# A change to a kernel

A Trainium2 kernel in raw Bass. Each change is traced through the code before it is run; then its result is given, and at the end why.

## The inputs

From the reference program:

~~~python
D_MODEL = 1024
BATCH = 1
SEQ = 512
DEPTH = 2
N_MIXERS = 3
BLOCK = 128
ROPE_THETA = 500000.0
ROPE_FRAC = 4
EPS = 1e-6
NEG_INF = -1e30
A_HEADS = 8
A_QK_DIM = 128
A_ROPE_DIM = A_QK_DIM // ROPE_FRAC
A_NOPE_DIM = A_QK_DIM - A_ROPE_DIM
A_V_DIM = 128
A_KV_RANK = 256
IDX_HEADS = 16
IDX_DIM = 64
TOPK_MAX = 256
B_HEADS = 16
B_KV_HEADS = 4
B_HEAD_DIM = 64
B_WINDOW = 128
C_HEADS = 8
C_HEAD_DIM = 128
C_BRANCHES = ((128, 1), (512, 4), (2048, 16))
MEM_LEN = 256
MEM_HEADS = 4
MEM_HEAD_DIM = 64
MEM_WIDTH = MEM_HEADS * MEM_HEAD_DIM
D_FF = 2816
CONV_WIDTH = 3
MIX_WIDTH = 1024
OUT_IN = MIX_WIDTH + MEM_WIDTH
A_SPLITS = (A_HEADS * A_QK_DIM, A_KV_RANK, A_ROPE_DIM, IDX_HEADS * IDX_DIM, IDX_DIM, IDX_HEADS, MEM_WIDTH)
B_SPLITS = (B_HEADS * B_HEAD_DIM, B_KV_HEADS * B_HEAD_DIM, B_KV_HEADS * B_HEAD_DIM, MEM_WIDTH)
C_SPLITS = (C_HEADS * C_HEAD_DIM, C_HEADS * C_HEAD_DIM, C_HEADS * C_HEAD_DIM, MEM_WIDTH)
N_A = len(range(0, DEPTH, N_MIXERS))
EXPAND = 2
def setup_inputs(seed=0):
    out = dict(first_inputs(seed))
    for name, value in second_inputs(seed + 1).items():
        if name != "x":
            out[name + "_2"] = value
    return out
def setup_inputs(seed=0):
    import zlib
    import numpy as np
    out = dict(_drawn_inputs(seed))
    spreads = {}
    factors = {'g_mem': 8.0,
     'a_kv_norm': 6.797,
     'b_sinks': 5.94,
     'f_conv_b': 2.875,
     'a_norm_2': 5.295,
     'kv_norm_2': 64.0,
     'cmp_pos_k_2': 58.858,
     'cmp_pos_v_2': 30.176,
     'b_norm_2': 64.0,
     'final_norm_2': 29.799,
     'g_ffn': 3.87}
    for name, (base, spread) in spreads.items():
        noise = np.random.default_rng([zlib.crc32(name.encode()), seed]).standard_normal(out[name].shape)
        drawn = base * np.exp(spread * noise) if base else spread * noise
        out[name] = __import__('jax').numpy.asarray(drawn.astype(out[name].dtype))
    for name, factor in factors.items():
        out[name] = (out[name] * factor).astype(out[name].dtype)
    return out
~~~

## The kernel

This version passes the check below. Parts that the changes do not touch are left out, as marked.

~~~python
import concourse.bass as bass
from concourse import mybir
from contextlib import ExitStack
P = 128
S = 512
D = 1024
DT = D // P
NB = S // P
CB = 8
CW = CB * P
MEM = 256
FT = 2816 // P
# ... lines 13 to 16 left out
EPS = 1e-6
NEG = -1e30
TAKEN = -3e38
TOPK = 128
NCMP = 32
# ... lines 22 to 30 left out
CH, NCHUNKS = {}, 0
for _name, _count in STAGES:
    CH[_name] = NCHUNKS
# ... lines 34 to 37 left out
         ("nkv_w", 4), ("gates", 1), ("nz", 8), ("nq", 8), ("nout", 8)]
TL, _t = {}, 0
# ... lines 40 to 46 stand in the diff
    RP[_name] = _t
    _t += _count
NORMS = [("amix", 8), ("mem", 8), ("ckv", 2), ("affn", 8), ("bmix", 8), ("bffn", 8), ("conv", 8), ("final1", 8),
         ("kv2", 8), ("q2", 8), ("final2", 8)]
# ... lines 51 to 57 stand in the diff
QUEUE = [name for name in SUMMED if name not in BEHIND]
# ... lines 59 to 66 stand in the diff
TN, _t = {}, 0
for _name, _count in TURNS:
    TN[_name] = _t
# ... lines 70 to 75 left out
        self.name, self.tiles, self.chunks, self.dv, self.scale = name, tiles, chunks, dv, scale
        self.units = [(hh, b, branch) for branch in branches for hh, b in units]
# ... lines 78 to 89 left out
        hh, b, _ = self.units[u]
        return b * (P // self.dv) + hh
    def keys(self, j):
        _, b, branch = self.units[j]
# ... lines 94 to 101 left out
IDX_SCORES = 8 * len(IDX_UNITS)
def _attentions():
    made, score, unit, tile, done = {}, IDX_SCORES, 0, 0, 0
    pair = [(hh, b) for hh in range(2) for b in range(NB)]
    for name, tiles, units, branches, chunks, dv, dim, out0 in (
# ... lines 107 to 112 left out
        score, unit, tile, done = score + n, unit + n, tile + tiles, done + tiles * len(branches)
    return made
# ... lines 115 to 127 stand in the diff
    NCONST += _count
SHUF128 = [(i + 16) % 32 for i in range(32)]
SHUF64 = [(i + 8) % 16 if i < 16 else i for i in range(32)]
class At:
    def __init__(self, base, i=0, per=0):
        assert per % 2 == 0
        self.v = base + i * per if per else base
        self.par = base % 2
        self.half = base // 2 + i * (per // 2) if per else base // 2
        self.args = (base, i, per)
    def __add__(self, k):
        return At(self.args[0] + k, *self.args[1:])
# ... lines 140 to 150 left out
    def begin(self, i, per):
        self.shift, self.at = i * per, self.n
    def end(self, per, trips):
        assert self.n - self.at == per, (self.n - self.at, per)
        self.n, self.shift = self.at + per * trips, 0
def build(nc, wstream, xin, memin, posin, vecin, cstin, tab2in, out):
# ... lines 157 to 160 left out
    def put(name, cols, dt=f32, at=None):
        if at is None:
            at, place[0] = place[0], place[0] + -(-4 * cols // 32) * 32
            assert place[0] <= nc.sbuf_top, (name, place[0] - nc.sbuf_top)
        return nc.alloc_sbuf_tensor_at(name, [P, cols], dt, offset=at)
    xT = put("xT", DT * S)
# ... lines 167 to 169 left out
    KB = 1024
# ... lines 171 to 177 left out
    qs, qn = put("qs", 2 * S, at=sc0 + 18 * KB), put("qn", 2 * S, at=sc0 + 22 * KB)
    vraw, ysb = put("vraw", S, at=sc0 + 26 * KB), put("ysb", S, at=sc0 + 28 * KB)
    om = put("om", S, at=sc0 + 26 * KB)
    ktmp = put("ktmp", 2 * S, at=sc0 + 4 * KB)
# ... lines 182 to 185 left out
    sq, hf = put("sq", 2 * S, at=sc0 + 12 * KB), put("hf", 4 * S, at=sc0 + 16 * KB)
    fr, zr, fac2 = put("fr", S, at=sc0 + 6 * KB), put("zr", S, at=sc0 + 26 * KB), put("fac2", S, at=sc0 + 28 * KB)
    kvf = put("kvf", 2 * S, at=sc0 + 24 * KB)
    g0 = place[0]
# ... lines 190 to 199 stand in the diff
    widx = put("widx", NB * 16)
    nsink = put("nsink", 16)
    spare = put("spare", 8)
# ... lines 203 to 206 left out
    a_k, a_v = put("a_k", 2 * S, at=g0 + 20 * KB), put("a_v", 2 * S, at=g0 + 24 * KB)
    c_hi, c_lo = put("c_hi", 2 * S, f32r, at=g0 + 28 * KB), put("c_lo", 2 * S, f32r, at=g0 + 32 * KB)
    kidx, tab128 = put("kidx", 2 * S, at=g0 + 36 * KB), put("tab128", 2 * S, at=g0 + 40 * KB)
    bias_a, score = put("bias_a", 3 * S, at=g1 + 20 * KB), put("score", 3 * S, at=g1 + 26 * KB)
    mem_k0, mem_v0 = put("mem_k0", 4 * MEM, at=g1 + 32 * KB), put("mem_v0", 2 * MEM, at=g1 + 36 * KB)
    ckv = put("ckv", 2 * S, at=g1 + 38 * KB)
    posi, posf = put("posi", S, i32, at=g1 + 8 * KB), put("posf", S, at=g1 + 10 * KB)
    ang, turns = put("ang", S, at=g1 + 12 * KB), put("turns", S, at=g1 + 14 * KB)
# ... lines 215 to 224 left out
    hidf = [put("hidf_k", 2 * P, at=g1 + 38 * KB), put("hidf_v", 2 * P, at=g1 + 43 * KB)]
    hid_hi, hid_lo = put("hid_hi", 4 * P, f32r, at=g1 + 39 * KB), put("hid_lo", 4 * P, f32r, at=g1 + 41 * KB)
# ... lines 227 to 233 stand in the diff
    def V(name, k=0):
        return vec[:, VC[name] + k:VC[name] + k + 1]
# ... lines 236 to 238 left out
    def C(name, k=0, n=1):
        return cst[:, CC[name] + k:CC[name] + k + n]
    def causal(b):
# ... lines 242 to 244 left out
    MX, NEGM = range(2)
    def of_pass(tile, g, r, n=1):
        return tile[:, (g % 2) * 8 + r:(g % 2) * 8 + r + n]
    with ExitStack() as ctx:
# ... lines 249 to 252 left out
        pj = [bank("pj0"), bank("pj1")]
        ps = [bank("ps0"), bank("ps1")]
        pt = [bank("pt0"), bank("pt1")]
        po = [bank("po0"), bank("po1")]
        px = po[1]
        ld = {n: sem(f"loaded_{n}") for n in ("mem", "vec", "cst", "pos", "tab2")}
        x_loaded = [sem(f"x_loaded{k}") for k in range(DT // 2)]
# ... lines 260 to 262 left out
        chunk_used = sem("chunk_used")
        pj_free = [sem("pj_free0"), sem("pj_free1")]
        setup = sem("setup")
        x_ready = sem("x_ready")
        sq_ready, sq_used = sem("sq_ready"), sem("sq_used")
        var_ready, rs_ready = sem("var_ready"), sem("rs_ready")
# ... lines 269 to 275 left out
        rest_summed, rest_used = sem("rest_summed"), sem("rest_used")
        hf_ready, hhi_ready = sem("hf_ready"), sem("hhi_ready")
        h_ready = [sem("h_ready0"), sem("h_ready1")]
# ... lines 279 to 286 left out
        roped = sem("roped")
        v_turned = sem("v_turned")
# ... lines 289 to 294 left out
        dve_step = sem("dve_step")
# ... lines 296 to 301 left out
        def all_normed(eng, name):
            for m in (-2, -1):
                eng.wait_ge(*normed(name, dict(NORMS)[name] + m))
# ... lines 305 to 310 stand in the diff
                if m in (0, 4):
# ... lines 312 to 318 stand in the diff
                for par in range(2):
                    c = At(par, i, 2)
                    sp.wait_ge(lo_ready, c.v + 1)
                    sp.dma_start(raw[:, par * CW:(par + 1) * CW],
                                 wstream[ds(c.v, 1), :, :].rearrange("a p c -> p (a c)")).then_inc(chunk_loaded[par], 16)
            for m in range(0, DT, 2):
                sp.wait_ge(*normed("final2", m + 1))
                here = slice(m * S, (m + 2) * S)
                sp.dma_start(out[:, here], xT[:, here]).then_inc(stored, 16)
            sp.wait_ge(stored, 16 * DT // 2)
        NORM = {
# ... lines 330 to 333 left out
            "kv2": (xT, S, "kv_norm", 0, h_hi, h_lo), "q2": (xT, S, "b_norm", 0, h_hi, h_lo),
# ... lines 335 to 341 stand in the diff
            def last(m):
                return (OT * (m + 1) - 1) // CB
            return range(last(j - 1) + 1 if j else 0, last(j) + 1)
        def sl(start, n):
            return slice(start, start + n) if isinstance(start, int) else ds(start, n)
        def attention_tiles(eng, ph, tile, links=None, per=0):
# ... lines 348 to 381 left out
            return ph.name in ("aq", "bq") or ph.name == "nq" and not (isinstance(i, int) and j >= ph.tiles - 2)
        def query_at(ph, i, j):
            if ph.name == "amem":
                return query_at(ATT["aq"], i, j + ATT["aq"].tiles)
# ... lines 386 to 396 left out
        @block.gpsimd
# ... lines 398 to 405 stand in the diff
                    pool.wait_ge(sq_ready, SQBASE[name] + m + 1)
                    if m > 1:
                        pool.wait_ge(rest_summed, (DT - 1) * k + m - 1)
                    before = sq[:, 0:S] if m == 1 else ssum[:, :]
                    nc.gpsimd.tensor_tensor(ssum[:, :], before, sq[:, (m % 2) * S:(m % 2 + 1) * S],
                                            ALU.add).then_inc(rest_summed, 1)
                    if name == "final1":
# ... lines 413 to 416 left out
                        nc.gpsimd.tensor_tensor(gsum[:, :], before, gsq[:, (m % 2) * S:(m % 2 + 1) * S],
# ... lines 418 to 437 stand in the diff
                here = slice(c.par * CW, (c.par + 1) * CW)
                nc.gpsimd.tensor_tensor(w_lo[:, here], raw[:, here], w_hi[:, here].bitcast(f32),
                                        ALU.subtract).then_inc(lo_ready, 1)
# ... lines 441 to 503 left out
        def _(act):
            act.sem_inc(sq_used, 2)
            def split_hi(c):
                if isinstance(c.v, int) and c.v >= NCHUNKS:
                    return
                act.wait_ge(chunk_loaded[c.par], c.half * 16 + 16)
                act.wait_ge(chunk_used, c.v + 1)
                nc.scalar.activation(w_hi[:, c.par * CW:(c.par + 1) * CW], raw[:, c.par * CW:(c.par + 1) * CW],
                                     ACT.Copy).then_inc(hi_ready, 1)
            def take(dst, t, c, n=S, func=ACT.Copy, scale=1.0, rows=slice(0, P)):
                act.wait_ge(chunk_used, c.v + 3)
                nc.scalar.activation(dst, pj[t.par][rows, 0:n], func, scale=scale).then_inc(pj_free[t.par], 1)
            def squares(name, waits):
                src, n, _, _, _, _ = NORM[name]
                for m in range(dict(NORMS)[name]):
                    sem_, value = waits(m)
                    act.wait_ge(sem_, value)
                    act.wait_ge(sq_used, USED[name] + m + 1)
# ... lines 522 to 536 stand in the diff
                for m in range(dict(NORMS)[name]):
                    s = HFBASE[name] + m
                    act.wait_ge(hf_ready, s + 1)
                    nc.scalar.activation(hi[:, m * n:(m + 1) * n], hf[:, (s % 4) * S:(s % 4) * S + n],
                                         ACT.Copy).then_inc(hhi_ready, 1)
            def turn(t, c, number, dst, src, n=S, func=ACT.Copy, scale=1.0, taken=False):
                if not taken:
                    take(vraw[:, 0:n], t, c, n)
                act.wait_ge(v_turned, number + 1)
                return nc.scalar.activation(dst, src, func, scale=scale)
            def bank3(number, lo, n):
                return pt[number % 2][:, :].rearrange("p (b c) -> p b c", b=NB)[:, :, lo:lo + n]
# ... lines 549 to 687 left out
            def tables(k):
                tab = (tab64, tab128)[k]
# ... lines 690 to 720 stand in the diff
                take(qn[:, j % 2 * S:(j % 2 + 1) * S], t, c)
            def idx_tile(i, j, more):
                t = i * 2 + j
                for u, (hh, b) in enumerate(IDX_UNITS):
                    s = t * len(IDX_UNITS) + u
                    w = (b + 1) * P
                    act.wait_ge(score_done, s + 1)
                    act.wait_ge(idx_added, s + 1)
                    nc.scalar.activation(s_sb[:, (u % 2) * S:(u % 2) * S + w], ps[u % 2][:, 0:w],
                                         ACT.Relu).then_inc(score_taken, 1)
                    if u == 4 and more:
# ... lines 732 to 745 stand in the diff
                take(ckv[:, k * S:(k + 1) * S], t, c)
            tk = TL["ckv"]
            squares("ckv", lambda m: (pj_free[(tk + m) % 2], (tk + m) // 2 + 2))
            number = TN["memv"]
            for l in range(2):
                for k in range(4):
                    c, t = At(CH["mem"] + 4 * l + k), At(TL["mem"] + 4 * l + k)
                    split_hi(c + 2)
                    if k < 2:
# ... lines 755 to 765 stand in the diff
            attention("amem")
# ... lines 767 to 769 left out
            for k in range(2):
                c, t = At(CH["bfront"] + k), At(TL["bfront"] + k)
                split_hi(c + 2)
                act.wait_ge(roped, RP["bk"] + k + 1)
# ... lines 774 to 864 left out
        def _(dve):
# ... lines 866 to 875 left out
            def split_lo(c):
                if isinstance(c.v, int) and c.v >= NCHUNKS:
                    return
                dve.wait_ge(hi_ready, c.v + 1)
                here = slice(c.par * CW, (c.par + 1) * CW)
                nc.vector.tensor_tensor(w_lo[:, here], raw[:, here], w_hi[:, here].bitcast(f32),
                                        ALU.subtract).then_inc(lo_ready, 1)
            def complete(c):
                dve.wait_ge(chunk_used, c.v + 3)
            def means(name):
# ... lines 886 to 893 left out
                if name == "ckv":
# ... lines 895 to 899 left out
                    nc.vector.tensor_scalar(v4[:, 0:NB], vg[:, 0:NB], EPS, None, ALU.add).then_inc(var_ready, 1)
                    return
                for b in range(blocks):
                    last = nc.vector.tensor_scalar(v4[:, b:b + 1], sum_banks(name)[b][:, 0:1], 1.0 / (k * P), EPS,
                                                   ALU.mult, ALU.add)
                last.then_inc(var_ready, 1)
            def norm(name):
# ... lines 907 to 919 stand in the diff
                dve.wait_ge(fac_ready, SPREADS.index(name) + 1)
            def scaled(name, dst, t, n=S):
                nc.vector.tensor_tensor(dst, pj[t.par][:, 0:n], fac[name][:, 0:n], ALU.mult).then_inc(pj_free[t.par], 1)
# ... lines 923 to 947 left out
                def low(m):
                    if m % 2 == 0 or name == "ckv":
                        s = HFBASE[name] + m
                        dve.wait_ge(hhi_ready, SBASE[q] + m + 1)
                        here = slice(m * n, (m + 1) * n)
                        nc.vector.tensor_tensor(lo[:, here], hf[:, (s % 4) * S:(s % 4) * S + n], hi[:, here].bitcast(f32),
                                                ALU.subtract).then_inc(h_ready[m % 2], 1)
# ... lines 955 to 972 left out
            def rope(dst, src, tab, mask, t):
                rope_start(dst, src, tab, mask, t)
                return rope_end(dst, tab)
# ... lines 976 to 988 left out
            def query(ph, i, j, half):
# ... lines 990 to 994 left out
                tab, mask = {"aq": (tab128, SHUF128), "bq": (tab_b, SHUF64), "nq": (tab64, SHUF64)}[ph.name]
                if half == 0:
                    rope_start(dst, src, tab, mask, t)
                else:
                    rope_end(dst, tab).then_inc(roped, 1)
# ... lines 1000 to 1003 left out
            def bias(ph, u):
                _, b, branch = ph.units[u]
# ... lines 1006 to 1012 stand in the diff
                    return C("cmp", b * NCMP, NCMP)
                return causal(b)
            def maximum(ph, i, j, u):
# ... lines 1016 to 1022 left out
                dve.wait_ge(score_done, s + 1)
# ... lines 1024 to 1030 stand in the diff
                if ph.name == "bq":
                    h = (i * 2 + j) * 2 + ph.units[u][0]
# ... lines 1033 to 1079 left out
            def tile(ph, i, j):
                for u in range(ph.n):
# ... lines 1082 to 1090 left out
                    if last and p == 0:
                        if v == ph.at_gate and ph.name == "nq":
                            gate_output(ph, *last[:2])
                        if v == ph.at_lo:
                            output_lo(ph, *last[:2])
# ... lines 1096 to 1101 stand in the diff
                for part in range(0 if begun else 2):
                    query(ph, 0, 0, part)
# ... lines 1104 to 1108 left out
                end = ph.tiles - 1
# ... lines 1110 to 1147 left out
            def feed_forward(l):
                up, base = CH[f"up{l}"], TL[f"up{l}"]
                name = ("affn", "bffn")[l]
                def gated(i, n):
# ... lines 1152 to 1156 left out
                    link(nc.vector.tensor_scalar(fa[:, :], fr[:, :], w[2], VD("f_conv_b", i + (l * FT + n)), ALU.mult, ALU.add))
# ... lines 1158 to 1171 left out
                    nc.vector.tensor_tensor(G_lo[:, sl((i + n) * S, S)], fc[:, :], G_hi[:, sl((i + n) * S, S)].bitcast(f32),
                                            ALU.subtract).then_inc(g_ready, 1)
# ... lines 1174 to 1178 left out
                    link.begin(i, 3)
                    gated(i, 1)
# ... lines 1181 to 1192 stand in the diff
                link(nc.vector.tensor_scalar(ang[:, :], ang[:, :], 3.1415925, -3.1415925, ALU.min, ALU.max))
                link(nc.vector.scalar_tensor_tensor(out=turns[:, :], in0=ang[:, :], scalar=-1.0, in1=ang[:, :],
                                                    op0=ALU.mult, op1=ALU.max))
                nc.vector.tensor_scalar(turns[:, :], turns[:, :], -1.0, TWO_PI / 4, ALU.mult,
                                        ALU.add).then_inc(angle_ready, 1)
# ... lines 1198 to 1204 stand in the diff
                    link.mark(nc.vector.tensor_tensor(dst[:, here], src[:, here], fac[name][:, :], ALU.mult))
                link.catch()
            dve.wait_ge(ld["vec"], 16)
# ... lines 1208 to 1223 stand in the diff
            nc.vector.tensor_scalar(rsm[:, 0:NB], rsa[:, 0:NB], ATT["amem"].scale, None, ALU.mult)
            sines(0)
# ... lines 1226 to 1249 stand in the diff
                if half == 0:
                    rope_start(dst, qn[:, par * S:(par + 1) * S], tab_a, SHUF64, At(TL["idx"] + j, i, 2))
                else:
                    rope_end(dst, tab_a).then_inc(roped, 1)
            def idx_tile(i, j, more):
                t = i * 2 + j
                for u, (hh, b) in enumerate(IDX_UNITS):
# ... lines 1257 to 1261 left out
                    nc.vector.scalar_tensor_tensor(out=here, in0=s_sb[:, (u % 2) * S:(u % 2) * S + w],
                                                   scalar=widx[:, sl(b * 16 + t * 2 + hh, 1)], in1=here,
                                                   op0=ALU.mult, op1=ALU.add).then_inc(idx_added, 1)
                    if u < 2 and (more or j == 0):
# ... lines 1266 to 1283 stand in the diff
                link.mark(nc.vector.tensor_tensor(here, here, causal(b), ALU.add))
            link.catch()
# ... lines 1286 to 1362 left out
                        nc.vector.scalar_tensor_tensor(out=here, in0=here, scalar=VD("g_final", i + o), in1=px[:, :],
                                                       op0=ALU.mult, op1=ALU.mult).then_inc(x_scaled, 1)
# ... lines 1365 to 1390 left out
                nc.vector.tensor_tensor(kvf[:, here], pj[t.par][:, :], fac["kv2"][:, :], ALU.mult).then_inc(kv_scaled, 1)
# ... lines 1392 to 1439 left out
            def hidden_lo(which):
                here = slice(2 * which * P, 2 * (which + 1) * P)
                dve.wait_ge(hid_hi_ready, which + 1)
                nc.vector.tensor_tensor(hid_lo[:, here], HIDDEN[which][:, 0:2 * P], hid_hi[:, here].bitcast(f32),
                                        ALU.subtract).then_inc(hid_ready, 1)
            dve.wait_ge(ld["tab2"], 16)
            dve.wait_ge(zeroed, 3)
            for s, (kn, branch) in enumerate((("nk_s", "slc"), ("nk_w", "win"))):
                if s:
                    c, t = At(CH["cmp2"]), At(TL["cmp2"])
                    split_lo(c + 2)
                    complete(c)
# ... lines 1452 to 1458 stand in the diff
                    c, t = At(CH[stage] + k), At(TL[stage] + k)
                    split_lo(c + 2)
                    complete(c)
                    if k < 2:
                        scaled("kv2", qraw[:, :], t)
                        link(rope(ktmp[:, 0:S], qraw[:, :], tab64, SHUF64, t))
                        spread_keys(n_k[branch], k).then_inc(roped, 1)
# ... lines 1466 to 1475 left out
            dve.wait_ge(v_turned, TN["gates"])
# ... lines 1477 to 1483 stand in the diff
                    split_lo(c + 2)
# ... lines 1485 to 1491 left out
        def _(pe):
# ... lines 1493 to 1518 left out
                    mm.then_inc(chunk_used, 1)
# ... lines 1520 to 1526 stand in the diff
                    pe.wait_ge(rest_summed, (DT - 1) * (number + 1))
                    for b in range(NB):
# ... lines 1529 to 1535 stand in the diff
                                              ones[:, 0:1], start=m == 0, stop=m == k - 1)
                    mm.then_inc(sq_used, 1)
            def gained_sums():
# ... lines 1539 to 1541 left out
                                          start=True, stop=True)
# ... lines 1543 to 1549 stand in the diff
                else:
                    pe.wait_ge(rs_ready, q + 1)
                for b in range(n // P):
                    mm = nc.tensor.transpose(px[:, b * P:(b + 1) * P], root[:, b:b + 1].broadcast_to([P, P]), ident)
                mm.then_inc(factor_ready, 1)
# ... lines 1555 to 1563 left out
            def turn(t, number, src=None, width=P, blocks=NB):
                pe.wait_ge(pj_free[t.par], t.half + 2)
                src = vraw[:, :] if src is None else src
                for b in range(blocks):
                    mm = nc.tensor.transpose(pt[number % 2][0:width, b * P:(b + 1) * P], src[:, b * width:(b + 1) * width],
                                             ident)
                mm.then_inc(v_turned, 1)
# ... lines 1571 to 1740 left out
            def feed_forward(l):
                up, base = CH[f"up{l}"], TL[f"up{l}"]
                first_two(f"up{l}", ("affn", "bffn")[l])
                with pe.Fori(1, FT) as i:
                    for k in range(2):
# ... lines 1746 to 1754 stand in the diff
            def idx_query(i, j, some=range(CB)):
                project(At(CH["idx"] + j, i, 2), At(TL["idx"] + j, i, 2), h_hi, h_lo, some=some)
            def idx_tile(i, j, more):
                t = i * 2 + j
                pe.wait_ge(roped, RP["idx"] + t + 2)
                for u, (hh, b) in enumerate(IDX_UNITS):
                    w = (b + 1) * P
                    pe.wait_ge(score_taken, t * len(IDX_UNITS) + u + 1)
                    nc.tensor.matmul(ps[u % 2][:, 0:w], qs[:, j * S + b * P:j * S + (b + 1) * P],
                                     kidx[:, hh * S:hh * S + w], start=True, stop=True).then_inc(score_done, 1)
# ... lines 1765 to 1779 stand in the diff
            number = TN["memv"]
            for k in range(8):
# ... lines 1782 to 1793 left out
            pe.wait_ge(out_ready, ATT["amem"].first_tile + 2 + 1)
# ... lines 1795 to 1880 left out
def kernel(**inputs):
# ... lines 1882 to 1952 left out
    for which in ("k", "v"):
# ... lines 1954 to 1967 left out
    def tiles(v):
# ... lines 1969 to 1981 stand in the diff
    n = np.arange(NCMP)[None, :]
    cmp = [np.where((n < NCMP - 1) & (16 * n + 31 <= b * P + q), 0.0, NEG) for b in range(NB)]
    def rotation(dim, at):
        rot = dim // 4
        freq = (np.float64(500000.0) ** (-np.arange(0, rot, 2) / rot)).astype(f)
        inv, sgn = np.zeros(P, f), np.zeros(P, f)
        for h in range(0, P, dim):
            inv[h + at:h + at + rot] = np.concatenate([freq, freq])
            sgn[h + at:h + at + rot] = np.concatenate([-np.ones(rot // 2), np.ones(rot // 2)])
# ... lines 1991 to 1998 stand in the diff
    def feature_major(x, n):
# ... lines 2000 to 2011 left out
~~~

## The check

Each version is built for the chip and then run in the instruction-level simulator with its race detector on. The run must end, and the outputs must be finite and agree with the reference within bounds. A version can fail by a data race, a semaphore race, a deadlock, NaN or inf, wrong values, a read of memory that it has not written, or a refusal by the build. The simulator fills memory that was never written with NaN and refuses most reads of bytes that still belong to an earlier tile. The race detector takes semaphore waits and drains, with what follows from them, as order. Queue order serves between TensorE's matmuls and transposes, except in the row-tile case below; on another engine it does not order a compute instruction's write after an earlier compute instruction's read, whatever the distance. It also counts as data races, when nothing orders them, two engines on one PSUM bank and 32-partition quadrant, reads included; two matmuls from different row tiles of one tiling mode into one bank and quadrant; and two Pool instructions in which different Q7 cores both read or both write the same 16 partitions, the cores being counted from each operand's start partition. A wait on an engine's compute instruction covers its earlier compute instructions. Most reads of SBUF or PSUM bytes last written under another tensor's name are refused, padding included.

## Change 1, to the kernel above

~~~diff
--- before.py
+++ after.py
@@ -40,7 +40,7 @@
 for _name, _count in TILES:
     TL[_name] = _t
     _t += _count
-ROPES = [("kidx", 1), ("krope", 1), ("idx", 8), ("aq", 8), ("bk", 2), ("bq", 8), ("nk_s", 2), ("nk_w", 2),
+ROPES = [("kidx", 1), ("idx", 8), ("aq", 8), ("bk", 2), ("bq", 8), ("nk_s", 2), ("nk_w", 2),
          ("nq", 8)]
 RP, _t = {}, 0
 for _name, _count in ROPES:
@@ -51,7 +51,7 @@
 NQ = {name: q for q, (name, _) in enumerate(NORMS)}
 PLAIN = ("final1", "final2")
 LATE = ("amix", "affn", "bmix", "bffn", "conv", "kv2", "q2")
-BEHIND = {"amix": None, "affn": "aout", "bmix": "down0", "bffn": "bout", "final1": "down1", "kv2": "cout",
+BEHIND = {"affn": "aout", "bmix": "down0", "bffn": "bout", "final1": "down1", "kv2": "cout",
           "final2": "nout"}
 STATS = [name for name, _ in NORMS if name != "q2"]
 SUMMED = [name for name in STATS if name != "conv"]
@@ -59,8 +59,8 @@
 SQBASE = {name: sum(dict(NORMS)[n] for n in SUMMED[:k]) for k, name in enumerate(SUMMED)}
 USED = {name: sum(dict(NORMS)[n] for n in QUEUE[:k]) for k, name in enumerate(QUEUE)}
 SBASE = [sum(k for n, k in NORMS[:q] if n not in PLAIN) for q in range(len(NORMS) + 1)]
-HFBASE = {"mem": 0, "ckv": 8}
-SPREADS = ("amix", "affn", "bmix", "bffn", "kv2")
+HFBASE = {"ckv": 0}
+SPREADS = ("amix", "mem", "affn", "bmix", "bffn", "kv2")
 RESIDUALS = {name: DT * k for k, name in enumerate(("aout", "down0", "bout", "down1", "cout", "nout"))}
 NBASE = [sum(k for n, k in NORMS[:q] if n != "final1") for q in range(len(NORMS) + 1)]
 TURNS = [("widx", 1), ("memv", 4), ("bv", 2), ("nv_s", 2), ("cmpv", 1), ("nv_w", 2), ("gates", 1)]
@@ -115,13 +115,13 @@
 ATT = _attentions()
 VECS = [("g_mix", 16), ("g_ffn", 16), ("g_mem", 8), ("g_final", 8), ("a_norm", 8), ("kv_norm", 8), ("b_norm", 8),
         ("final_norm", 8), ("a_kv_norm", 2), ("f_conv_w", 2 * 3 * FT), ("f_conv_b", 2 * FT), ("a_conv_w", 3 * CT),
-        ("sinks", 16), ("pos_k", 18), ("pos_v", 18)]
+        ("sinks", 16), ("pos_k", 18), ("pos_v", 18), ("half", 2), ("inv128", 1), ("sgn128", 1), ("inv64", 1), ("sgn64", 1),
+        ("rowvalid", 1)]
 VC, NVEC = {}, 0
 for _name, _count in VECS:
     VC[_name] = NVEC
     NVEC += _count
-CONSTS = [("ident", P), ("causal", S), ("band", 2 * P), ("cmp", NB * NCMP), ("half", 2), ("inv128", 1), ("sgn128", 1),
-          ("inv64", 1), ("sgn64", 1), ("rowvalid", 1)]
+CONSTS = [("ident", P), ("causal", S), ("band", 2 * P), ("cmp", NB * NCMP)]
 CC, NCONST = {}, 0
 for _name, _count in CONSTS:
     CC[_name] = NCONST
@@ -190,10 +190,11 @@
     half = FT * S * 4
     place[0] += 2 * half
     g1 = g0 + half
-    tab64, ones = put("tab64", 2 * S), put("ones", P)
-    cst, vec = put("cst", NCONST), put("vec", NVEC)
+    tab64, fac_mem = put("tab64", 2 * S), put("fac_mem", MEM)
+    cst, vec, ones = put("cst", NCONST), put("vec", NVEC), put("ones", 8)
     v4, r4, mhalf = put("v4", 8), put("r4", 8), put("mhalf", 8)
     rsm, rsa, rsq, rck = put("rsm", 8), put("rsa", 8), put("rsq", 8), put("rck", 8)
+    rv = put("rv", 8)
     stats = put("stats", 8)
     lsum, esink, coef = put("lsum", 16), put("esink", 16), put("coef", 16)
     m8 = put("m8", 24)
@@ -227,7 +228,7 @@
     zsil = put("zsil", 8 * S, at=g1)
     fac_f = put("fac_f", S, at=sc0 + 24 * KB)
     fac = {"amix": put("fac_a", S, at=g1 + 42 * KB), "affn": fac_f, "bmix": put("fac_b", S, at=g1 + 40 * KB), "bffn": fac_f,
-           "conv": fac_f, "kv2": put("fac_n", S, at=g1 + 16 * KB)}
+           "conv": fac_f, "kv2": put("fac_n", S, at=g1 + 16 * KB), "mem": fac_mem}
     tab_a, tab_b = put("tab_a", 2 * S, at=g0 + 16 * KB), put("tab_b", 2 * S, at=g1 + 36 * KB)
     mem_k, mem_v = [mem_k0, mem_k1], [mem_v0, mem_v1]
     ident = cst[:, CC["ident"]:CC["ident"] + P]
@@ -305,6 +306,7 @@
         @block.sync
         def _(sp):
             sp.dma_start(vec[:, :], vecin).then_inc(ld["vec"], 16)
+            sp.dma_start(posi[:, :], posin).then_inc(ld["pos"], 16)
             for m in range(0, DT, 2):
                 here = slice(m * S, (m + 2) * S)
                 sp.dma_start(xT[:, here], xin[:, here]).then_inc(x_loaded[m // 2], 16)
@@ -312,7 +314,6 @@
                     par = m // 4
                     sp.dma_start(raw[:, par * CW:(par + 1) * CW],
                                  wstream[par:par + 1, :, :].rearrange("a p c -> p (a c)")).then_inc(chunk_loaded[par], 16)
-            sp.dma_start(posi[:, :], posin).then_inc(ld["pos"], 16)
             sp.dma_start(cst[:, :], cstin).then_inc(ld["cst"], 16)
             sp.dma_start(memT[:, :], memin).then_inc(ld["mem"], 16)
             with sp.Fori(1, NCHUNKS // 2) as i:
@@ -335,7 +336,7 @@
             "final2": (xT, S, "final_norm", 0, None, None)}
         HIDDEN = [po[0], ps[0]]
         def sum_banks(name):
-            return (*ps, *po) if name == "ckv" else (*ps, *pt)
+            return {"ckv": (*ps, *po), "mem": (pt[1], po[0])}.get(name, (*ps, *pt))
         def settle(eng):
             eng.sem_inc(settled, 1)
         def chunks_of(j):
@@ -398,8 +399,8 @@
         def _(pool):
             nc.gpsimd.memset(ones[:, :], 1.0)
             nc.gpsimd.memset(mhalf[:, :], -0.5)
-            nc.gpsimd.memset(score[:, :], 0.0)
             nc.gpsimd.memset(v4[:, :], 1.0).then_inc(setup, 1)
+            nc.gpsimd.memset(score[:, :], 0.0).then_inc(setup, 1)
             def add_squares(name):
                 k = list(BEHIND).index(name)
                 for m in range(1, DT):
@@ -418,20 +419,11 @@
                                                 ALU.add).then_inc(gsum_ready, 1)
             def inverse_root(name):
                 pool.wait_ge(var_ready, STATS.index(name) + 1)
-                nc.gpsimd.tensor_tensor(r4[:, :], v4[:, :], mhalf[:, :], ALU.pow).then_inc(rs_ready, 1)
-            def low(name):
-                src, n, _, _, hi, lo = NORM[name]
-                for m in range(1, dict(NORMS)[name], 2):
-                    s = HFBASE[name] + m
-                    pool.wait_ge(hhi_ready, SBASE[NQ[name]] + m + 1)
-                    here = slice(m * n, (m + 1) * n)
-                    nc.gpsimd.tensor_tensor(lo[:, here], hf[:, (s % 4) * S:(s % 4) * S + n], hi[:, here].bitcast(f32),
-                                            ALU.subtract).then_inc(h_ready[1], 1)
+                root = rv if name == "mem" else r4
+                nc.gpsimd.tensor_tensor(root[:, :], v4[:, :], mhalf[:, :], ALU.pow).then_inc(rs_ready, 1)
             pool.wait_ge(setup, 1)
-            add_squares("amix")
             inverse_root("amix")
             inverse_root("mem")
-            low("mem")
             def split_lo(c):
                 pool.wait_ge(hi_ready, c.v + 1)
                 pool.wait_ge(lo_ready, c.v + 2)
@@ -522,15 +514,16 @@
                     nc.scalar.activation(sq[:, (m % 2) * S:(m % 2) * S + n], src[:, m * n:(m + 1) * n],
                                          ACT.Square).then_inc(sq_ready, 1)
             def gained(name, i, j):
-                _, _, gain, first, hi, _ = NORM[name]
+                src, n, gain, first, hi, _ = NORM[name]
                 m = i * 2 + j
                 scale = gg[:, sl(m, 1)] if name == "conv" else vec[:, sl(m + VC[gain] + first, 1)]
                 settle(act)
-                nc.scalar.activation(hi[:, sl(m * S, S)], xT[:, sl(m * S, S)], ACT.Copy,
+                nc.scalar.activation(hi[:, sl(m * n, n)], src[:, sl(m * n, n)], ACT.Copy,
                                      scale=scale).then_inc(hhi_ready, 1)
             def spread_factor(name):
+                n = NORM[name][1]
                 act.wait_ge(factor_ready, STATS.index(name) + 1)
-                nc.scalar.activation(fac[name][:, :], px[:, :],
+                nc.scalar.activation(fac[name][:, 0:n], px[:, 0:n],
                                      ACT.Copy).then_inc(fac_ready, 1)
             def norm_hi(name):
                 _, n, _, _, hi, _ = NORM[name]
@@ -690,31 +683,25 @@
                 act.wait_ge(angle_ready, k + 1)
                 nc.scalar.activation(tab[:, S:2 * S], ang[:, :], ACT.Sin)
                 nc.scalar.activation(tab[:, 0:S], turns[:, :], ACT.Sin).then_inc(sin_ready, 1)
+            act.wait_ge(setup, 1)
+            nc.scalar.activation(spare[:, :], mhalf[:, :], ACT.Sin)
             act.wait_ge(ld["vec"], 16)
             for m in range(DT):
                 act.wait_ge(x_loaded[m // 2], 16)
                 gained("amix", m // 2, m % 2)
-                if m >= 2:
-                    act.wait_ge(rest_summed, m - 1)
-                nc.scalar.activation(sq[:, (m % 2) * S:(m % 2 + 1) * S], xT[:, m * S:(m + 1) * S],
-                                     ACT.Square).then_inc(sq_ready, 1)
-                if m in (1, 5):
-                    split_hi(At(m // 4))
-            tables(0)
+                if m in (0, 5):
+                    split_hi(At(m // 5))
+            squares("amix", lambda m: (x_loaded[m // 2], 16))
             c, t = At(CH["afront"]), At(TL["afront"])
             split_hi(c + 2)
-            act.wait_ge(rest_used, 1)
             take(qn[:, 0:S], t, c)
+            tables(0)
             spread_factor("amix")
+            act.wait_ge(ld["mem"], 16)
+            for m in range(DT):
+                gained("mem", m // 2, m % 2)
             split_hi(c + 3)
-            act.wait_ge(rest_summed, DT - 1)
-            squares("mem", lambda m: (ld["mem"], 16))
-            tables(1)
-            norm_hi("mem")
-            all_normed(act, "mem")
-            act.wait_ge(v_turned, TN["widx"] + 1)
-            nc.scalar.activation(widx[:, :].rearrange("p (b c) -> p b c", b=NB), bank3(TN["widx"], 0, 16),
-                                 ACT.Copy, scale=1024.0 ** -0.5)
+            split_hi(c + 4)
             def idx_query(i, j):
                 c, t = At(CH["idx"] + j, i, 2), At(TL["idx"] + j, i, 2)
                 act.wait_ge(roped, RP["idx"] + j + i * 2)
@@ -732,14 +719,20 @@
                         idx_query(i, j + 2)
                 if more:
                     split_hi(At(CH["idx"] + j + 4, i, 2))
-            for j in range(2):
-                split_hi(At(CH["idx"] + j + 2))
-                idx_query(0, j)
+            idx_query(0, 0)
+            act.wait_ge(v_turned, TN["widx"] + 1)
+            nc.scalar.activation(widx[:, :].rearrange("p (b c) -> p b c", b=NB), bank3(TN["widx"], 0, 16),
+                                 ACT.Copy, scale=1024.0 ** -0.5)
+            squares("mem", lambda m: (ld["mem"], 16))
+            tables(1)
+            split_hi(At(CH["idx"] + 3))
+            idx_query(0, 1)
             with act.Fori(0, 3) as i:
                 idx_tile(i, 0, True)
                 idx_tile(i, 1, True)
             idx_tile(3, 0, False)
             idx_tile(3, 1, False)
+            spread_factor("mem")
             for k in range(2):
                 c, t = At(CH["ckv"] + k), At(TL["ckv"] + k)
                 split_hi(c + 2)
@@ -755,11 +748,15 @@
                         act.wait_ge(chunk_used, c.v + 3)
                         for hh in range(2):
                             last = nc.scalar.activation(mem_k[l][:, (2 * k + hh) * MEM:(2 * k + hh + 1) * MEM],
-                                                        pj[t.par][:, 0:MEM], ACT.Copy, scale=C("half", hh))
+                                                        pj[t.par][:, 0:MEM], ACT.Copy, scale=V("half", hh))
                         last.then_inc(pj_free[t.par], 1)
                     else:
-                        turn(t, c, number, mem_v[l][:, :].rearrange("p (b c) -> p b c", b=2)[:, :, (k - 2) * P:(k - 1) * P],
-                             pt[number % 2][:, 0:MEM].rearrange("p (b c) -> p b c", b=2), n=MEM)
+                        take(vraw[:, 0:MEM], t, c, n=MEM)
+                        act.wait_ge(v_turned, number + 1)
+                        for b in range(MEM // P):
+                            at = b * 256 + (k - 2) * P
+                            nc.scalar.activation(mem_v[l][:, at:at + P], pt[number % 2][:, b * P:(b + 1) * P], ACT.Copy,
+                                                 scale=rv[:, b:b + 1])
                         number += 1
             norm_hi("ckv")
             attention("aq")
@@ -907,13 +904,13 @@
                 means(name)
                 apply(name)
             def lowest(name, m, j):
-                _, _, gain, first, hi, lo = NORM[name]
+                src, n, gain, first, hi, lo = NORM[name]
                 s = SBASE[NQ[name]] + m
                 dve.wait_ge(hhi_ready, s + 1)
                 scale = gg[:, sl(m, 1)] if name == "conv" else vec[:, sl(m + VC[gain] + first, 1)]
-                here = sl(m * S, S)
+                here = sl(m * n, n)
                 settle(dve)
-                nc.vector.scalar_tensor_tensor(out=lo[:, here], in0=xT[:, here], scalar=scale,
+                nc.vector.scalar_tensor_tensor(out=lo[:, here], in0=src[:, here], scalar=scale,
                                                in1=hi[:, here].bitcast(f32), op0=ALU.mult,
                                                op1=ALU.subtract).then_inc(h_ready[j], 1)
             def have_factor(name):
@@ -1006,7 +1003,7 @@
                 if branch == "topk" and b:
                     return bias_a[:, (b - 1) * S:(b - 1) * S + (b + 1) * P]
                 if branch == "mem":
-                    return C("causal", 0, MEM)
+                    return fac_mem[:, :]
                 if branch == "band":
                     return C("band", P, P) if b == 0 else C("band", 0, 2 * P)
                 if branch == "cmp":
@@ -1024,7 +1021,8 @@
                 dve.wait_ge(exp_done, a + 1)
                 settle(dve)
                 nc.vector.tensor_tensor_reduce(out=s_sb[:, par * S:par * S + w], in0=ps[par][:, 0:w], in1=bias(ph, u),
-                                               scale=1.0, scalar=-3.0e38, op0=ALU.add, op1=ALU.max,
+                                               scale=1.0, scalar=-3.0e38,
+                                               op0=ALU.mult if ph.units[u][2] == "mem" else ALU.add, op1=ALU.max,
                                                accum_out=ST(MX, par)).then_inc(score_taken, 1)
                 dve.wait_ge(score_taken, s + 3)
                 _, b, branch = ph.units[u]
@@ -1096,6 +1094,8 @@
             LINKS = {"aq": 2 * (2 + 1), "amem": 0, "bq": 2 * (2 + 2), "bmem": 0, "nq": 2 * (2 + 6)}
             def attention(name, begun=False):
                 ph = ATT[name]
+                if name == "amem":
+                    have_factor("mem")
                 if name == "nq":
                     dve.wait_ge(silu_ready, CT + dict(STAGES)["nz"])
                     take_query(ph, 0, 0)
@@ -1181,12 +1181,13 @@
                 link.end(3, FT - 1)
                 residual(f"down{l}", DOWN_CHUNKS)
             def angles(k):
-                width, tab = (("64", tab64), ("128", tab128))[k]
+                width = ("64", "128")[k]
                 if k:
                     dve.wait_ge(sin_ready, k)
-                link(nc.vector.tensor_scalar(ang[:, :], posf[:, :], C("inv" + width), None, ALU.mult))
+                link(nc.vector.tensor_scalar(ang[:, :], posf[:, :], V("inv" + width), None, ALU.mult))
                 link(nc.vector.tensor_scalar(turns[:, :], ang[:, :], 1.0 / TWO_PI, ROUNDER, ALU.mult, ALU.add))
                 link(nc.vector.tensor_scalar(turns[:, :], turns[:, :], ROUNDER, None, ALU.subtract))
+            def reduced():
                 for part in (PI_HI, PI_LO):
                     link(nc.vector.scalar_tensor_tensor(out=ang[:, :], in0=turns[:, :], scalar=-part, in1=ang[:, :],
                                                         op0=ALU.mult, op1=ALU.add))
@@ -1198,7 +1199,7 @@
             def sines(k):
                 width, tab = (("64", tab64), ("128", tab128))[k]
                 dve.wait_ge(sin_ready, k + 1)
-                link(nc.vector.tensor_scalar(tab[:, S:2 * S], tab[:, S:2 * S], C("sgn" + width), None, ALU.mult))
+                link(nc.vector.tensor_scalar(tab[:, S:2 * S], tab[:, S:2 * S], V("sgn" + width), None, ALU.mult))
             def tables_by_factor(dst, src, name):
                 for part in range(2):
                     here = slice(part * S, (part + 1) * S)
@@ -1208,16 +1209,17 @@
             nc.vector.tensor_scalar(nsink[:, :], vec[:, VC["sinks"]:VC["sinks"] + 16], -1.0, None, ALU.mult)
             nc.vector.tensor_tensor(gg[:, :], vec[:, VC["g_final"]:VC["g_final"] + DT],
                                     vec[:, VC["a_norm"]:VC["a_norm"] + DT], ALU.mult)
+            dve.wait_ge(ld["pos"], 16)
+            link(nc.vector.tensor_copy(posf[:, :], posi[:, :]))
+            angles(0)
             for m in range(DT):
                 lowest("amix", m, m % 2)
-                if m in (1, 5):
-                    split_lo(At(m // 4))
-            dve.wait_ge(ld["pos"], 16)
-            link(nc.vector.tensor_copy(posf[:, :], posi[:, :]))
-            dve.wait_ge(ld["cst"], 16)
-            angles(0)
+                if m in (0, 5):
+                    split_lo(At(m // 5))
+            reduced()
+            split_lo(At(2))
             means("amix")
-            split_lo(At(2))
+            angles(1)
             dve.wait_ge(rs_ready, 1)
             link(nc.vector.tensor_copy(rsa[:, 0:NB], r4[:, 0:NB]))
             nc.vector.tensor_tensor(rsq[:, 0:NB], rsa[:, 0:NB], rsa[:, 0:NB], ALU.mult)
@@ -1226,24 +1228,22 @@
             have_factor("amix")
             tables_by_factor(tab_a, tab64, "amix")
             c, t = At(CH["afront"]), At(TL["afront"])
-            complete(c + 1)
-            scaled("amix", qn[:, S:2 * S], t + 1)
             link(rope(ktmp[:, S:2 * S], qn[:, 0:S], tab_a, SHUF64, t))
             for hh in range(2):
-                last = nc.vector.tensor_scalar(kidx[:, hh * S:(hh + 1) * S], ktmp[:, S:2 * S], C("half", hh), None,
+                last = nc.vector.tensor_scalar(kidx[:, hh * S:(hh + 1) * S], ktmp[:, S:2 * S], V("half", hh), None,
                                                ALU.mult)
             last.then_inc(roped, 1)
+            complete(c + 1)
+            scaled("amix", vraw[:, :], t + 1)
             split_lo(At(CH["afront"] + 3))
-            means("mem")
-            angles(1)
-            apply("mem")
-            sines(1)
-            t = At(TL["afront"] + 1)
-            link(rope(ktmp[:, 0:S], qn[:, S:2 * S], tab128, SHUF128, t))
-            for par in range(2):
-                last = nc.vector.tensor_copy(a_k[96:P, par * S:(par + 1) * S], ktmp[96:P, 0:S])
-            last.then_inc(roped, 1)
-            tables_by_factor(tab128, tab128, "amix")
+            reduced()
+            split_lo(At(CH["afront"] + 4))
+            def rope_key():
+                t = At(TL["afront"] + 1)
+                sines(1)
+                link(rope(ktmp[:, 0:S], vraw[:, :], tab128, SHUF128, t))
+                for par in range(2):
+                    nc.vector.tensor_copy(a_k[96:P, par * S:(par + 1) * S], ktmp[96:P, 0:S])
             def idx_query(i, j, half):
                 par = j % 2
                 dst = qs[:, par * S:(par + 1) * S]
@@ -1266,18 +1266,18 @@
                         idx_query(i, j + 1, u)
                 if more:
                     split_lo(At(CH["idx"] + j + 4, i, 2))
-            for j in range(2):
-                split_lo(At(CH["idx"] + j + 2))
-                if j == 0:
-                    idx_query(0, 0, 0)
-                    idx_query(0, 0, 1)
-            with dve.Fori(0, 3) as i:
-                link.begin(i, 4)
-                idx_tile(i, 0, True)
-                idx_tile(i, 1, True)
-            link.end(4, 3)
-            idx_tile(3, 0, False)
-            idx_tile(3, 1, False)
+                lowest("mem", t, j)
+            idx_query(0, 0, 0)
+            idx_query(0, 0, 1)
+            split_lo(At(CH["idx"] + 3))
+            for t in range(8):
+                idx_tile(t // 2, t % 2, t < 6)
+                if t == 0:
+                    means("mem")
+                if t == 1:
+                    rope_key()
+                if t == 2:
+                    tables_by_factor(tab128, tab128, "amix")
             rows = [(b, score[:, (b - 1) * S:(b - 1) * S + (b + 1) * P], m8[:, (b - 1) * 8:b * 8]) for b in range(1, NB)]
             dve.wait_ge(idx_added, IDX_SCORES + 2)
             for b, here, _ in rows:
@@ -1452,7 +1452,7 @@
                     for hh in range(2):
                         last = nc.vector.tensor_scalar(
                             cmp_k[:, :].rearrange("p (g h n) -> p g h n", g=4, h=2)[:, :, hh, :],
-                            pj[t.par][:, 0:P].rearrange("p (g n) -> p g n", g=4), C("half", hh), None, ALU.mult)
+                            pj[t.par][:, 0:P].rearrange("p (g n) -> p g n", g=4), V("half", hh), None, ALU.mult)
                     last.then_inc(pj_free[t.par], 1)
                 stage = ("nkv_s", "nkv_w")[s]
                 for k in range(4):
@@ -1477,7 +1477,7 @@
             scaled("kv2", vraw[:, :], t)
             dve.wait_ge(gate_done, 1)
             early = gate[:, 0:16]
-            link(nc.vector.tensor_scalar(early, early, C("rowvalid"), None, ALU.mult))
+            link(nc.vector.tensor_scalar(early, early, V("rowvalid"), None, ALU.mult))
             with dve.Fori(0, 4) as i:
                 for k in range(2):
                     c, t = At(CH["nz"] + k, i, 2), At(TL["nz"] + k, i, 2)
@@ -1520,7 +1520,7 @@
             def norm(name):
                 sums(name)
                 spread(name)
-            def sums(name):
+            def sums(name, some=range(DT)):
                 n, k = NORM[name][1], dict(NORMS)[name]
                 if name in BEHIND:
                     number = list(BEHIND).index(name)
@@ -1529,7 +1529,8 @@
                         mm = nc.tensor.matmul(ps[0][:, b:b + 1], ssum[:, b * P:(b + 1) * P], ones[:, 0:1],
                                               start=True, stop=True)
                     mm.then_inc(rest_used, 1)
-                for m in range(0 if name in BEHIND else k):
+                    return
+                for m in some[:k]:
                     pe.wait_ge(sq_ready, SQBASE[name] + m + 1)
                     for b in range(n // P):
                         mm = nc.tensor.matmul(sum_banks(name)[b][:, 0:1], sq[:, (m % 2) * S + b * P:(m % 2) * S + (b + 1) * P],
@@ -1543,7 +1544,7 @@
                 mm.then_inc(g_used, 1)
             def spread(name):
                 n, q = NORM[name][1], STATS.index(name)
-                root = r4
+                root = rv if name == "mem" else r4
                 if name == "ckv":
                     root = rck
                     pe.wait_ge(rck_ready, 1)
@@ -1746,9 +1747,9 @@
                         project(At(up + k, i, 2), At(base + k, i, 2), h_hi, h_lo)
                 down(f"down{l}", DOWN_CHUNKS, FT, g_ready, (l + 1) * FT + 1)
             project(At(CH["afront"]), At(TL["afront"]), h_hi, h_lo, norm="amix")
+            sums("amix")
             pe.wait_ge(ld["cst"], 16)
-            sums("amix")
-            for some in (range(5), range(5, CB)):
+            for some in (range(4), range(4, CB)):
                 project(At(CH["afront"] + 1), At(TL["afront"] + 1), h_hi, h_lo, some=some)
                 if 0 in some:
                     spread("amix")
@@ -1765,15 +1766,16 @@
                     if u < 4 and more:
                         idx_query(i, j + 2, range(2 * u, 2 * u + 2))
             idx_query(0, 0)
-            turn(At(TL["afront"] + 1), TN["widx"], qn[:, S:2 * S])
-            sums("mem")
-            idx_query(0, 1)
-            spread("mem")
+            turn(At(TL["afront"] + 1), TN["widx"])
+            for k in range(CB):
+                idx_query(0, 1, range(k, k + 1))
+                sums("mem", range(k, k + 1))
             with pe.Fori(0, 3) as i:
                 idx_tile(i, 0, True)
                 idx_tile(i, 1, True)
             idx_tile(3, 0, False)
             idx_tile(3, 1, False)
+            spread("mem")
             for k in range(2):
                 project(At(CH["ckv"] + k), At(TL["ckv"] + k), h_hi, h_lo)
             sums("ckv")
@@ -1969,13 +1971,6 @@
         return np.ascontiguousarray(v.reshape(-1, P).T)
     def positions(e):
         return np.concatenate([tiles(e.reshape(-1)), np.zeros((P, 2), f)], 1)
-    vec = np.concatenate([
-        tiles(a["g_mix"].reshape(-1)), tiles(a["g_ffn"].reshape(-1)), tiles(a["g_mem"]), tiles(a["g_final"]),
-        tiles(a["a_norm_2"][0]), tiles(a["kv_norm_2"]), tiles(a["b_norm_2"][0]), tiles(a["final_norm_2"]),
-        tiles(a["a_kv_norm"][0]), tiles(a["f_conv_w"].reshape(-1)), tiles(a["f_conv_b"].reshape(-1)),
-        tiles(a["a_conv_w_2"][0].reshape(-1)), np.broadcast_to(a["b_sinks"][0], (P, 16)),
-        positions(a["cmp_pos_k_2"]), positions(a["cmp_pos_v_2"])], 1)
-    assert vec.shape[1] == NVEC
     q, k = np.arange(P)[:, None], np.arange(P)[None, :]
     hide_later = np.where(k > q, NEG, 0.0)
     hide_far = np.where(k <= q, NEG, 0.0)
@@ -1991,8 +1986,15 @@
         return inv[:, None], sgn[:, None]
     inv128, sgn128 = rotation(128, 96)
     inv64, sgn64 = rotation(64, 0)
-    cst = np.concatenate([np.eye(P), np.zeros((P, S - P)), hide_later, hide_far, hide_later, *cmp,
-                          (q < 64), (q >= 64), inv128, sgn128, inv64, sgn64, (q >= 31)], 1).astype(f)
+    vec = np.concatenate([
+        tiles(a["g_mix"].reshape(-1)), tiles(a["g_ffn"].reshape(-1)), tiles(a["g_mem"]), tiles(a["g_final"]),
+        tiles(a["a_norm_2"][0]), tiles(a["kv_norm_2"]), tiles(a["b_norm_2"][0]), tiles(a["final_norm_2"]),
+        tiles(a["a_kv_norm"][0]), tiles(a["f_conv_w"].reshape(-1)), tiles(a["f_conv_b"].reshape(-1)),
+        tiles(a["a_conv_w_2"][0].reshape(-1)), np.broadcast_to(a["b_sinks"][0], (P, 16)),
+        positions(a["cmp_pos_k_2"]), positions(a["cmp_pos_v_2"]),
+        (q < 64), (q >= 64), inv128, sgn128, inv64, sgn64, (q >= 31)], 1).astype(f)
+    assert vec.shape[1] == NVEC
+    cst = np.concatenate([np.eye(P), np.zeros((P, S - P)), hide_later, hide_far, hide_later, *cmp], 1).astype(f)
     assert cst.shape[1] == NCONST
     angle = (inv64 * np.arange(S, dtype=f)[None, :]).astype(np.float64)
     tab2 = np.concatenate([np.cos(angle), np.sin(angle) * sgn64], 1).astype(f)
~~~

### Trace

1. Hunks, in order.
   - `ROPES` drops `krope`, so `RP["idx"]` goes from 2 to 1.
   - `amix` leaves `BEHIND`; `HFBASE` and `SPREADS` change.
   - `half`, `inv*`, `sgn*` and `rowvalid` move from `cst` to `vec`.
   - `fac_mem` and `rv` are new, and `ones` shrinks to 8 columns.
   - `posi` loads earlier. Mem sums use `pt[1]` and `po[0]`.
   - Pool: the `score` memset follows the `setup` increment and gets a second one; `add_squares("amix")` and `low("mem")` go; mem's root goes to `rv`.
   - ACT: `gained` and `spread_factor` take mem; amix squares go through `squares`; the order around `idx_query` changes; `mem_v` is scaled by `rv`.
   - DVE: `lowest` takes mem; the `mem` bias becomes a multiply by `fac_mem`; `angles` is split; the `cst` wait goes; `vraw` replaces `qn[:, S:2*S]`; `rope_key` moves into the index loop, which is unrolled.
   - PE: `sums("mem")` is interleaved with `idx_query(0, 1)`, and `spread("mem")` comes later.
   - Host: `vec` and `cst` are rebuilt.

2. Is `setup` still enough? ACT's `act.wait_ge(setup, 1)` covers the memsets of `ones` and `mhalf`, which precede the `v4` memset on Pool. PE reads `ones` in `sums("amix")` after `sq_ready`, which ACT raises after that wait. `score` is cleared before `inverse_root("amix")`, so DVE's `dve.wait_ge(rs_ready, 1)` covers it. Both orders stand.

3. Does dropping `dve.wait_ge(ld["cst"], 16)` expose `causal(b)`? PE waits for `cst` before `spread("amix")`; `factor_ready`, ACT's `fac_ready` and DVE's `have_factor("amix")` follow. `half`, `inv` and `sgn` now sit in `vec`, for which both engines wait. The reads are covered.

4. Squares: `USED` gives amix 0 and mem 8. With the initial `act.sem_inc(sq_used, 2)`, amix m=0 waits for 1, m=2 for 3 (PE's m=0 done), m=7 for 8; mem m=0 waits for 9, which is amix m=6 done. Parity slots of `sq` match. PE interleaves one project step and one mem sum per `k`, k=0, 4 and 7 alike, and `some[:k]` leaves each one-element range whole. The two groups use `pj[1]` against `pt[1]`/`po[0]`, so no bank is shared. `turn(..., TN["widx"])` uses `pt[0]`. No clash.

5. Factor counts: `SPREADS` has amix 0, mem 1; ACT issues them in that order. `STATS` has mem at 1, so `spread("mem")` waits for `rs_ready` 2. Pool writes `rv`, leaving `r4` alone. ACT reads `rv` after `factor_ready` 2. `sums("ckv")` overwrites `po[1]` only after ckv squares, which ACT issues after `spread_factor("mem")`. Arithmetic: `fac_mem` varies by memory token along the free dimension, and `rv[:, b:b + 1]` by token along partitions; both match their uses. Bmem reads the same dedicated `fac_mem` later.

6. Chunk order: both splitters do 0, 1, 2, 3, 4, 5. ACT's `split_hi(c + 4)` waits for `chunk_used` 5, chunk 2 finished; PE reaches that in `idx_query(0, 0)`, needing DVE's `split_lo(At(2))`, issued before `means("amix")`. `angles(1)` waits for `sin_ready` 1 from `tables(0)`, whose `angle_ready` 1 DVE raises earlier in `reduced()`. No cycle appears.

7. With `krope` gone, do the `roped` counts still guard `qn`? First the starting value is needed. PE's `idx_tile` waits for `roped` at `RP["idx"] + t + 2`. In the passing code at t=0 that is 4, while DVE has finished `kidx`, `krope` and index tile 0, three ropes; index tile 1 is roped only inside DVE's `idx_tile(0, 0)`, under `if u < 2`, after it consumes the scores of u=0. So a start of 0 would hang the passing code, and the count must start at 1. The line `act.wait_ge(roped, RP["bk"] + k + 1)` fits that: it then means the previous rope is done. The initial increment itself is among the lines left out.

8. ACT's `idx_query` waits for `RP["idx"] + j + i * 2`. With a start of 1, this means every rope up to two before this one is done, which suits two `qn` slots.
   - Before: tile 0 waits for 2, `kidx` done (it reads `qn[:, 0:S]`); tile 1 waits for 3, `krope` done (it read `qn[:, S:2 * S]`).
   - After: tile 0 waits for 1, met at the start. Tile 1 waits for 2, `kidx` done. Tile 2 waits for 3, tile 0 roped, correct for slot 0. Tile 7 waits for 8, tile 5 roped, also correct.
   Only tile 0 is off: `kidx` is now the rope immediately before it, yet both use slot 0.

9. The pair: DVE's `link(rope(ktmp[:, S:2 * S], qn[:, 0:S], tab_a, SHUF64, t))` reads `qn[:, 0:S]`. ACT's `idx_query(0, 0)` runs `take(qn[:, j % 2 * S:...], t, c)` with j=0 and writes the same 2 KiB. Does another wait order them?
   - ACT after `spread_factor("amix")`: `gained("mem", ...)` waits only for `ld["mem"]`.
   - `split_hi(c + 3)` waits for `chunk_used` 4 and the load of chunk 3, which follows chunk 1's low part.
   - `split_hi(c + 4)` waits for `chunk_used` 5 and the load of chunk 4. The sync queue's wait is `lo_ready` at `c.v + 1`, the low part of chunk 2, issued on DVE before the rope.
   - `take` waits for `chunk_used` 5. PE's chunk 2 goes to `pj[0]`, freed by ACT's own earlier take; it does not need DVE's `scaled` on `pj[1]`. PE's `turn`, which does, comes after this projection.
   - `split_lo(At(CH["afront"] + 3))` comes after the rope, but ACT's chain does not wait for it before the take.
   DVE starts this rope after the same `fac_ready` that ACT raises, so both run on from that point with no return edge. The Trainium skill's overview says engines run in parallel unless a semaphore stands between them. The write after read is unordered.

10. Remaining places: `vraw` is read by PE's `turn` and DVE's `rope_key` (t=1), and ACT rewrites it only after the index tiles and their `idx_added` waits. `tab128` is scaled at t=2, after `rope_key`. `a_k`'s rows lose their own `roped` increment, but later DVE `roped` increments cover them. `ktmp` against `s_sb` turns on offsets left out. Space grows by roughly 0.6 KiB.

11. Weighing: a build refusal or hang is not indicated, and arithmetic closes. The missing `kidx` guard on `qn[:, 0:S]` is unordered on every schedule, whichever side lands first, so the race detector should report ACT's write against DVE's read early in the kernel. The expected first failure is a data race.

Verdict before the run: it fails with a data race (chance of passing: 10 in 100).

### Result

The version failed with a data race.

~~~text
RaceCondition: Single-core race (core 0)
WRITE(qn_64) without proper synchronization with prior op READ(qn_64) which is DVE instruction #37, but this WRITE is only synchronized with DVE instructions through #26.
Prior Instruction I-3973 : DVE StreamShuffle out=[dt.float32@rtmp_62_set:[[512, 128], [1, 512]]] in=[dt.float32@qn_64_set:[[1024, 128], [1, 512]]] mask=(8, 9, 10, 11, 12, 13, 14, 15, 0, 1, 2, 3, 4, 5, 6, 7, 16, 17, 18, 19, 20, 21, 22, 23, 24, 25, 26, 27, 28, 29, 30, 31)  update:S[dve_step]++1
Current Instruction I-667 : ACT Activation wait:S[chunk_used]>=5 out=[dt.float32@qn_64_set:[[1024, 128], [1, 512]]] in=[dt.float32@pj0_set:[[512, 128], [1, 512]], 0, 1, 0] func=ActivationFunctionType.Copy  update:S[pj_free0]++1
~~~

## Trying a fix

Steps 8 and 9 found this. The message's READ, DVE instruction #37, is the `StreamShuffle` of the `kidx` rope; its WRITE is ACT's index-tile-0 `take`, carrying `chunk_used` >= 5 and ordered only through DVE #26. ACT must first wait for the `kidx` increment of `roped`.

~~~diff
--- before.py
+++ after.py
@@ -720,4 +720,5 @@
                 if more:
                     split_hi(At(CH["idx"] + j + 4, i, 2))
+            act.wait_ge(roped, RP["idx"] + 1)
             idx_query(0, 0)
             act.wait_ge(v_turned, TN["widx"] + 1)
~~~

With the inferred start of 1, `RP["idx"] + 1` is 2, reached by the `kidx` increment, which follows every read of `qn[:, 0:S]`. That rope needs only ACT work issued before the new wait, so no cycle appears. Later tiles already have the right counts. The remaining risk is a second race or an uninitialised read that this early stop hid, above all in the moved mem norm, `vraw` and `ktmp`, whose neighbours are partly left out. Chance of passing: 70 in 100.

The patched version passed the check.

The pass confirms that ordering ACT's tile 0 `take` after `kidx` cures the fault; it was not run on a chip. The patch gives up the overlap of that `take` with `kidx`, including the two `tensor_scalar` writes after the rope. The forecast's "follows every read of `qn[:, 0:S]`" is too wide: index tiles 0, 2, 4 and 6 read it later. Untested: moving `kidx`'s `take` and rope to `qn[:, S:2 * S]`, which tile 1's wait already guards.

## Why change 1 failed

A buffer slot may be rewritten on one engine only when waits, direct or through other engines, order the write after the slot's last reader on another. The rule rests on the check's race detector and on the Trainium skill's overview, which calls unsynchronised concurrent access to one memory a real hazard. Before the change, `krope` stood between `kidx` and tile 0, so tile 0's wait for 2 covered the rope. A chip could form `kidx` from overwritten data; that was not run.

The trace in hindsight. The forecast was right. Steps 7 to 9 decided it and hold: the start value 1 was inferred from the passing code's wait of 4 against three ropes, tile 0's wait was found met at the start, and ACT's other waits were shown not to reach the rope. Tile 2's wait for 3 and tile 7's for 8 recount correctly. The start itself rested on left-out lines; the message and the pass agree with it. Step 10's `ktmp` against `s_sb` rested on left-out offsets; the patched version passes without touching it, so the simulator raised no objection there.

To carry over. When an entry is removed from a counted sequence that also guards alternating buffer slots, recompute each wait for the first trips: a wait for two entries back no longer protects a slot when its last reader becomes the immediately preceding entry.
